# A change to a kernel

A Trainium2 kernel in raw Bass. Each change is traced through the code before it is run; then its result is given, and at the end why.

## The inputs

From the reference program:

~~~python
D_MODEL = 1024
BATCH = 1
SEQ = 1024
DEPTH = 2
S5_WIDTH = 256
S5_GROUP = 16
S5_GROUPS = S5_WIDTH // S5_GROUP
S5_STATE = 64
S5_DT_MIN = 0.001
S5_DT_MAX = 0.1
DSA_HEADS = 8
DSA_HEAD_DIM = 64
DSA_WIDTH = DSA_HEADS * DSA_HEAD_DIM
DSA_KV_DIM = 64
IDX_HEADS = 4
IDX_DIM = 64
DSA_TOPK_MAX = 256
Q_BLOCK = 128
RET_HEADS = 4
RET_HEAD_DIM = 64
RET_WIDTH = RET_HEADS * RET_HEAD_DIM
RET_CHUNK = 128
ROPE_BASE = 10000.0
REL_BUCKETS = 32
REL_MAX_DIST = 128
D_FF = ((8 * D_MODEL // 3 + 255) // 256) * 256
MIX_WIDTH = S5_WIDTH + DSA_WIDTH + RET_WIDTH
IN_SPLITS = (S5_WIDTH,
             DSA_WIDTH, DSA_KV_DIM, DSA_KV_DIM,
             IDX_HEADS * IDX_DIM, IDX_DIM, IDX_HEADS,
             RET_WIDTH, RET_WIDTH, RET_WIDTH, RET_WIDTH)
IN_WIDTH = sum(IN_SPLITS)
RMS_EPS = 1e-6
GN_EPS = 1e-6
NEG_INF = -1e30
kernel_name = "hybrid_s5_dsa_retention_trunk"
_drawn_inputs = setup_inputs
def setup_inputs(seed: int = 0) -> dict:
    key = jax.random.key(seed)
    ks = jax.random.split(key, 24)
    f32 = jnp.float32
    nrm = lambda k, s: jax.random.normal(k, s, f32)
    G, N, P = S5_GROUPS, S5_STATE, S5_GROUP
    lo, hi = math.log(S5_DT_MIN), math.log(S5_DT_MAX)
    return {
        "x": nrm(ks[0], (BATCH, SEQ, D_MODEL)),
        "w_in": nrm(ks[1], (DEPTH, D_MODEL, IN_WIDTH)) * D_MODEL ** -0.5,
        "w_out": nrm(ks[2], (DEPTH, MIX_WIDTH, D_MODEL)) * MIX_WIDTH ** -0.5,
        "norm_mix": 1.0 + 0.02 * nrm(ks[3], (DEPTH, D_MODEL)),
        "ssm_a_re": -0.5 + 0.01 * nrm(ks[4], (DEPTH, G, N)),
        "ssm_a_im": math.pi * jnp.arange(N, dtype=f32)[None, None, :] + 0.01 * nrm(ks[5], (DEPTH, G, N)),
        "ssm_log_dt": lo + (hi - lo) * jax.random.uniform(ks[6], (DEPTH, G), f32),
        "ssm_b_re": nrm(ks[7], (DEPTH, G, N, P)) * (2.0 * P) ** -0.5,
        "ssm_b_im": nrm(ks[8], (DEPTH, G, N, P)) * (2.0 * P) ** -0.5,
        "ssm_c_re": nrm(ks[9], (DEPTH, G, P, N)) * (2.0 * N) ** -0.5,
        "ssm_c_im": nrm(ks[10], (DEPTH, G, P, N)) * (2.0 * N) ** -0.5,
        "ssm_d": nrm(ks[11], (DEPTH, G, P)),
        "ssm_glu_w": nrm(ks[12], (DEPTH, S5_WIDTH, S5_WIDTH)) * S5_WIDTH ** -0.5,
        "ssm_glu_b": 0.01 * nrm(ks[13], (DEPTH, S5_WIDTH)),
        "rel_bias": 0.5 * nrm(ks[14], (REL_BUCKETS, DSA_HEADS)),
        "ret_gn": 1.0 + 0.02 * nrm(ks[15], (DEPTH, RET_WIDTH)),
        "norm_ffn": 1.0 + 0.02 * nrm(ks[16], (DEPTH, D_MODEL)),
        "w_ffn_in": nrm(ks[17], (DEPTH, D_MODEL, 2 * D_FF)) * D_MODEL ** -0.5,
        "w_ffn_out": nrm(ks[18], (DEPTH, D_FF, D_MODEL)) * D_FF ** -0.5,
        "norm_final": 1.0 + 0.02 * nrm(ks[19], (D_MODEL,)),
    }
def setup_inputs(seed=0):
    import zlib
    import numpy as np
    out = dict(_drawn_inputs(seed))
    spreads = {}
    factors = {'ssm_a_re': 64.0,
     'ssm_a_im': 24.32,
     'ssm_log_dt': 200.0,
     'ssm_b_re': 32.616,
     'ssm_b_im': 33.512,
     'ssm_c_re': 32.768,
     'ssm_c_im': 33.16,
     'ssm_glu_b': 64.0,
     'ret_gn': 5.481,
     'norm_final': 22.936,
     'norm_ffn': 3.91}
    for name, (base, spread) in spreads.items():
        noise = np.random.default_rng([zlib.crc32(name.encode()), seed]).standard_normal(out[name].shape)
        drawn = base * np.exp(spread * noise) if base else spread * noise
        out[name] = __import__('jax').numpy.asarray(drawn.astype(out[name].dtype))
    for name, factor in factors.items():
        out[name] = (out[name] * factor).astype(out[name].dtype)
    return out
~~~

## The kernel

This version passes the check below. Parts that the changes do not touch are left out, as marked.

~~~python
from contextlib import ExitStack
import numpy as np
import concourse.bass as bass
from concourse import mybir
ALU = mybir.AluOpType
ACTF = mybir.ActivationFunctionType
F32 = mybir.dt.float32
F32R = mybir.dt.float32r
AX_X = mybir.AxisListType.X
ds = bass.ds
P = 128
T, D, DEPTH = 1024, 1024, 2
HALF = 512
KT = D // P
TT = HALF // P
# ... lines 16 to 19 left out
ROUNDS = TOPK // 8
# ... lines 21 to 25 left out
EPS = 1e-6
# ... lines 27 to 32 left out
U_VW, U_K, U_IK, U_IQ, U_RET, U_Q, N_PROJ = 2, 3, 4, 5, 7, 15, 19
# ... lines 34 to 58 left out
def weave(main, side, first=0, last=None):
    last = len(main) if last is None else last
    total = sum(cost(s) for s in side) or 1.0
    out, n, spent = [], 0, 0.0
    for i, unit in enumerate(main):
        out.append(unit)
        share = 0.0 if i < first else min(1.0, (i + 1 - first) / (last - first)) * total
        while n < len(side) and spent + cost(side[n]) / 2 <= share:
            spent += cost(side[n])
            out.append(side[n])
            n += 1
    return out + side[n:]
def blend(steps, others):
    out, n = [], 0
    for i, step in enumerate(steps):
        out.append(step)
        while n < len(others) and (n + 1) * len(steps) <= (i + 1) * len(others):
            out.append(others[n])
            n += 1
    return out + others[n:]
def rounds(b, first=0, last=ROUNDS):
    return [("round", b, r) for r in range(first, last)]
def retention_steps(l, h, first=0, last=14):
    return [("retention", l, h, s) for s in range(first, last)]
# ... lines 83 to 88 left out
def plan():
    counter = [0]
    def window(kind, l, h):
        n = {"proj": N_PROJ, "mixout": N_OUT, "ffn": len(FFN)}[kind]
        u = counter[0]
# ... lines 94 to 109 stand in the diff
    out += weave(main[:15], blend(retention_steps(0, 0, 4) + s5, rounds(3)), 2)
    side = [s for b in range(TT) for s in attend_steps(0, 0, b)] + [("attend_end", 0, 0, s) for s in range(2)]
    out += weave(main[15:], side, 0, 12)
    def late(l):
        sc = score_steps(l, 1)
        side = sc[:3] + blend(retention_steps(l, 1, 0, 2) + sc[3:] + retention_steps(l, 1, 2), rounds(4))
        for b in range(TT, NB):
            side += blend(attend_steps(l, 1, b), rounds(b + 1) if b + 1 < NB else [])
        return side + [("attend_end", l, 1, s) for s in range(2)]
    def mix_and_ffn(l, h, side, lead=()):
        mix = window("mixout", l, h)
        ffn = window("ffn", l, h)
        n_mix = round(len(side) * 9 / (9 + len(ffn) - 10))
# ... lines 123 to 140 stand in the diff
    side += blend(attend_steps(1, 0, 1), rounds(3, 16))
    for b in range(2, TT):
        side += attend_steps(1, 0, b)
    side += [("attend_end", 1, 0, s) for s in range(2)]
    out += weave(ffn, side, 0, len(ffn) - 10)
    out += norm()
    main = window("proj", 1, 1)
    out += [("fillnorm", "xs", 1, main[0][-1]), ("dma", "swap_x", main[0][-1])]
# ... lines 149 to 156 stand in the diff
PLAN = plan()
GEMMS = {"proj": N_PROJ, "mixout": N_OUT, "ffn": len(FFN)}
# ... lines 159 to 161 left out
def unit_width(u):
    kind, _, _, i = UNIT[u]
    return P * FF_CHUNKS[FFN[i][1]] if kind == "ffn" and FFN[i][0] == "down" else 1024
# ... lines 165 to 177 left out
    def add(self, sem, n=1):
        self.count[sem] = self.count.get(sem, 0) + n
        return self.count[sem]
    def now(self, sem):
        return self.count.get(sem, 0)
# ... lines 183 to 217 left out
def build_trunk(nc, x, w_in, w_out, norm_mix, a_re, a_im, log_dt, b_re, b_im, c_re, c_im, ssm_d, glu_w,
                glu_b, rel_bias, ret_gn, norm_ffn, w_ffn_in, w_ffn_out, norm_final, const, out, at):
    ctx = ExitStack()
    with ctx:
        def sb(name, shape, dt=F32, where=None):
            return (where or ctx).enter_context(nc.sbuf_tensor(name, shape, dt))
# ... lines 224 to 228 left out
        ident, ones = table("ident"), table("ones")
# ... lines 230 to 236 left out
        xs = sb("xs", [P, KT, HALF])
# ... lines 238 to 244 left out
        tmp = sb("tmp", [P, 4, HALF])
        ssq = sb("ssq", [P, HALF])
        with ExitStack() as place:
            a_hi = sb("a_hi", [P, 6, HALF], F32R, place)
            a_lo = sb("a_lo", [P, 6, HALF], F32R, place)
        area = sb("area", [P, 6144])
        mixed = sb("mixed", [P, 3072])
        scratch = sb("scratch", [P, 6144])
        gains = sb("gains", [P, 2 * DEPTH, KT])
        gn_row = sb("gn_row", [P, 256])
        s5p = sb("s5p", [P, 64, 8])
        s5_glu = sb("s5_glu", [P, 2, 256])
        s5_col = sb("s5_col", [P, 2, 2])
        s5_ct = sb("s5_ct", [P, 2, 8, 32])
        s5_bb = sb("s5_bb", [P, 2, 8, 16])
# ... lines 260 to 265 stand in the diff
        rsum = sb("rsum", [P, HEADS])
        rinv = sb("rinv", [P, HEADS])
        gsum = sb("gsum", [P, 4, TT * RH])
        state = sb("state", [P, 2, 2, 64])
# ... lines 270 to 274 left out
        gate, atmp = tmp[:, 2, :], tmp[:, 3, :]
        xa = area[:, 0:4096].rearrange("p (k c) -> p k c", k=KT)
# ... lines 277 to 313 left out
        x_dram = nc.dram_tensor("x_half", [2, P, KT * HALF], F32).ap()
        bias_dram = nc.dram_tensor("bias_rows", [HEADS, P, 384], F32).ap()
        def bank(group, a=0, b=None):
            first, n = GROUPS[group]
            return psum[:, first * 512 + a:first * 512 + (n * 512 if b is None else b)]
        def mix_source(h, k):
            cols = slice(h * HALF, (h + 1) * HALF)
            return uy[:, k, cols] if k < 2 else ao[:, k - 2, :] if k < 6 else ret_o[:, k - 6, :]
        def w_lo(u, n=1024):
# ... lines 323 to 329 stand in the diff
                 "relu_ready", "score_added", "mask_ready", "mask0_ready", "mask1_ready", "logits_c", "logits_d",
                 "nmax_ready", "p_ready", "turned_c", "turned_d", "ptc_ready", "ptd_ready", "values_ready",
# ... lines 332 to 340 left out
        sems = {n: ctx.enter_context(nc.semaphore(n)) for n in names}
# ... lines 342 to 349 left out
        def _(eng):
            st = Counts()
            def load(u):
# ... lines 353 to 358 left out
                dst = w_raw[:, u % 3, 0:unit_width(u)].rearrange("p (k c) -> p k c", c=width)
# ... lines 360 to 388 left out
                for src in sources:
                    w = src.shape[-1]
                    eng.dma_start(dst[:, :, a:a + w], src).then_inc(sems[f"raw_loaded{u % 3}"], 16)
                    a += w
            def params(l):
                def par(dst, src):
                    eng.dma_start(dst, src, allow_slow_non_contiguous=True).then_inc(sems["params_loaded"], 16)
# ... lines 396 to 404 left out
            def load_s5(l):
                def par(dst, src):
                    eng.dma_start(dst, src).then_inc(sems["s5_loaded"], 16)
# ... lines 408 to 413 left out
            def store_group(g, h):
                eng.dma_start(x_tiles(h, 4 * g, 4 * g + 4), xs[:, 4 * g:4 * g + 4, :]).then_inc(sems[f"x_out{g}"], 16)
                st.add(f"x_out{g}", 16)
            def load_group(g, h):
                eng.wait_ge(sems[f"x_out{g}"], st.now(f"x_out{g}"))
                eng.dma_start(xs[:, 4 * g:4 * g + 4, :], x_tiles(h, 4 * g, 4 * g + 4)).then_inc(sems[f"x_in{g}"], 16)
# ... lines 420 to 422 left out
            for dst, src in ((gains[:, 0:DEPTH, :], norm_mix.rearrange("l (k p) -> p l k", p=P)),
                             (gains[:, DEPTH:2 * DEPTH, :], norm_ffn.rearrange("l (k p) -> p l k", p=P))):
                eng.dma_start(dst, src, allow_slow_non_contiguous=True).then_inc(sems["const_loaded"], 16)
# ... lines 426 to 435 left out
            for step in PLAN:
                what = step[0]
                if what in GEMMS:
# ... lines 439 to 443 left out
                    if kind == "ffn" and i and FFN[i - 1][0] == "down":
                        st.add("x_added")
                        _, c, m = FFN[i - 1]
                        if c == LAST_CHUNK:
# ... lines 448 to 451 left out
                            if h == 0 and m == KT - 1:
                                if l == 0:
                                    eng.wait_ge(sems["x1_stored"], 16)
                                eng.wait_ge(sems["square_ready"], st.now("square_ready"))
                                for g in range(2):
                                    load_group(g, 1)
                                if l == 0:
                                    eng.wait_ge(sems["unit_done"], u)
                                    eng.dma_start(xa, x_tiles(0, 0, KT)).then_inc(sems["xa_loaded"], 16)
# ... lines 461 to 473 left out
                elif step[:2] == ("dma", "store_x1_first"):
                    eng.wait_ge(sems["boot_dve"], TT)
                    eng.wait_ge(sems["boot_act"], TT)
                    eng.dma_start(x_tiles(1, 0, KT), xa).then_inc(sems["x1_stored"], 16)
# ... lines 478 to 483 left out
                elif step[:2] == ("dma", "swap_x"):
                    eng.wait_ge(sems["norm_tmp"], st.now("norm_tmp"))
# ... lines 486 to 489 left out
                elif step[:2] == ("dma", "load_final"):
                    eng.dma_start(x_final, x_tiles(0, 0, KT)).then_inc(sems["final_loaded"], 16)
                    eng.dma_start(gain_row, norm_final.rearrange("(o c) -> o c", o=1).to_broadcast([P, D])).then_inc(
# ... lines 493 to 501 left out
        def _(eng):
# ... lines 503 to 510 left out
            def tile_lo(k, src):
                n = st.add("h_hi_ready")
                if k % 2 == 0:
                    eng.wait_ge(sems["h_hi_ready"], n)
                    eng.tensor_tensor(h_lo[:, k, :], src, h_hi[:, k, :].bitcast(F32), ALU.subtract).then_inc(
# ... lines 516 to 522 stand in the diff
                    eng.tensor_tensor(ssq[:, :], ssq[:, :], tmp[:, m % 2, :], ALU.add).then_inc(sems["ssq_added"], 1)
                    st.add("ssq_added")
            def masks(l, h, b, j):
# ... lines 526 to 551 left out
            for step in PLAN:
                what = step[0]
                if what == "fillnorm":
                    if step[2:] == (0, 0):
                        weight_lo(0)
                    for k in range(KT):
                        tile_lo(k, tmp[:, k % 4, :])
                elif what == "fillmix":
                    for k in range(KT):
                        tile_lo(k, mix_source(step[2], k))
                elif what in GEMMS:
                    kind, l, h, i, u = step
                    if i < GEMMS[kind]:
                        weight_lo(u + 1)
                    if kind == "mixout" and i:
                        add_square(i - 1)
                    if kind == "ffn" and i:
                        did, c, f = FFN[i - 1]
                        if did == "up":
                            if (l, h, c, f) == (0, 0, 0, 0):
                                eng.wait_ge(sems["q_moved"], 16)
                            eng.wait_ge(sems["a_hi_ready"], st.add("a_hi_ready"))
                            eng.tensor_tensor(a_lo[:, f, :], atmp, a_hi[:, f, :].bitcast(F32), ALU.subtract).then_inc(
                                sems["a_lo_ready"], 1)
                        if did == "down" and c == LAST_CHUNK:
                            add_square(f)
# ... lines 578 to 586 left out
        def _(eng):
            st = Counts()
            act = eng.activation
            def prep(u):
                if u >= UNITS:
                    return
                n = unit_width(u)
                if u >= 2:
                    eng.wait_ge(sems["unit_done"], u - 1)
                eng.wait_ge(sems[f"raw_loaded{u % 3}"], LOADED[u])
                act(w_hi[:, u % 2, 0:n], w_raw[:, u % 3, 0:n], ACTF.Copy).then_inc(sems["hi_ready"], 1)
# ... lines 598 to 603 stand in the diff
                else:
                    if m == 1:
                        eng.wait_ge(sems["h_lo_pool"], st.now("h_lo_pool"))
                        eng.wait_ge(sems["h_lo_dve"], st.now("h_lo_dve"))
# ... lines 608 to 614 stand in the diff
                g = unit_bank("proj", j)
                cols = slice(h * HALF, (h + 1) * HALF)
                if U_RET <= j < U_Q:
                    if j in (U_RET + 3, U_Q - 1):
                        a = 0 if j < U_RET + 4 else 2
                        eng.wait_ge(sems["unit_done"], u)
                        for t in (0, 2):
                            act(r_in[:, t, a:a + 2, :].rearrange("p a c -> p (a c)"), bank(RET_BANKS[t]), ACTF.Copy).then_inc(
                                sems["rin_act"], 1)
                    return
                if j < U_VW:
                    dst = uy[:, j, cols]
                elif j == U_VW:
                    dst = gate
                elif j in (U_K, U_IK):
                    dst = (kT if j == U_K else ikT)[:, cols]
                elif j < U_RET:
                    dst = iqT[:, j - U_IQ, :]
                else:
                    dst = (q_next if (l, h) == (0, 1) else qT)[:, j - U_Q, :]
                eng.wait_ge(sems["unit_done"], u)
                act(dst, bank(g), ACTF.Copy, scale=DH ** -0.5 if j == U_K else 1.0).then_inc(sems["proj_out"], 1)
            def proj(l, h, i, u):
# ... lines 638 to 641 left out
                if i == U_VW + 2:
                    eng.wait_ge(sems["vw_turned"], st.add("vw_turned"))
                    act(vw[:, TT * h:TT * (h + 1), :], bank("E").rearrange("p (t c) -> p t c", t=TT), ACTF.Copy).then_inc(
                        sems["vw_ready"], 1)
            def mixout(l, h, i, u):
                if i < N_OUT:
                    prep(u + 1)
                if i:
                    st.add("x_added")
                    square(i - 1, xs[:, i - 1, :])
            def ffn(l, h, i, u):
                did, c, f = FFN[i - 1] if i else (None, 0, 0)
                if did == "gate":
                    eng.wait_ge(sems["unit_done"], u)
                    if st.now("atmp_ready"):
                        eng.wait_ge(sems["atmp_ready"], st.now("atmp_ready"))
                    act(gate, bank(unit_bank("ffn", i - 1)), ACTF.Silu).then_inc(sems["gate_ready"], 1)
                if i < len(FFN):
                    prep(u + 1)
                if did == "up":
                    eng.wait_ge(sems["atmp_ready"], st.add("atmp_ready"))
                    act(a_hi[:, f, :], atmp, ACTF.Copy).then_inc(sems["a_hi_ready"], 1)
# ... lines 664 to 672 left out
            def boot(t):
                put, done = boot_blocks(t)
                if put is not None:
                    eng.wait_ge(sems[f"xtok_loaded{put}"], 16)
                    if put == TT:
                        eng.wait_ge(sems["diag_ready"], 1)
                        eng.wait_ge(sems["h_lo_pool"], KT // 2)
                        eng.wait_ge(sems["h_lo_dve"], KT // 2)
                    if st.now("tok_ready"):
                        eng.wait_ge(sems["tok_ready"], st.now("tok_ready"))
                    st.add("tok_ready")
                    act(tmp[:, 0:2, :].rearrange("p a c -> p (a c)"), xtok[put], ACTF.Square,
                        accum_out=tok4[:, put % TT:put % TT + 1]).then_inc(sems["tok_ready"], 1)
                if done is not None:
                    st.add("boot_turned")
                    if done % 2:
                        eng.wait_ge(sems["boot_turned"], st.now("boot_turned"))
# ... lines 690 to 700 stand in the diff
                    act(s5p[:, 3, :], s5p[:, 2, :], ACTF.Exp).then_inc(sems["dt_ready"], 1)
                if s == 1:
# ... lines 703 to 705 left out
                    act(mag, adt, ACTF.Exp)
                    act(mag8, adt, ACTF.Exp, scale=float(S5_STEPS))
                    act(sin1, ang, ACTF.Sin)
                    act(cos1, cosarg, ACTF.Sin).then_inc(sems["trig_ready"], 1)
            def s5(l, s):
                hh, r = (0, s) if s < 6 else (1, s - 6)
                if s in (6, 12):
                    eng.wait_ge(sems["y_full"], st.add("y_full"))
                    act(uy[:, s // 6 - 1, :].rearrange("p (c j) -> p j c", j=8),
                        bank("C").rearrange("p (j c) -> p j c", j=8), ACTF.Gelu_apprx_tanh).then_inc(sems["y_ready"], 1)
                if s < 12 and r == 1:
                    for c, g in enumerate("CD"):
                        eng.wait_ge(sems[f"v_turned_{g.lower()}"], st.add(f"v_turned_{g.lower()}"))
                        act(Vt[:, :, c, :], bank(g).rearrange("p (m s) -> p m s", m=8), ACTF.Copy).then_inc(
                            sems[f"vt_{g.lower()}"], 1)
                if s < 12 and r == 3:
                    eng.wait_ge(sems["v_full"], st.add("v_full"))
                    for q in range(4):
                        o = 512 * (q % 2)
                        act(Ht[:, :, q, :], bank("CD"[q // 2], o, o + 256).rearrange("p (c s) -> p c s", c=2),
                            ACTF.Copy).then_inc(sems["ht_ready"], 1)
                if s == 13:
                    for n, g in enumerate("CD"):
                        eng.wait_ge(sems[f"glu_{g.lower()}"], st.add(f"glu_{g.lower()}"))
                        for m in range(2):
                            act(Z2[:, m, n * HALF:(n + 1) * HALF], bank(g, m * 512, m * 512 + 512), ACTF.Sigmoid,
                                bias=s5_col[:, 1, m:m + 1]).then_inc(sems["sig_ready"], 1)
            def scores(l, h, s):
# ... lines 734 to 736 left out
                for g in "CD":
                    eng.wait_ge(sems[f"dots_{g.lower()}"], st.add(f"dots_{g.lower()}"))
                    act(bank(g, 0, NK[b]), bank(g, 0, NK[b]), ACTF.Relu).then_inc(sems["relu_ready"], 1)
            def turned_out(at_, nk):
                for r, g in enumerate("cd"):
                    eng.wait_ge(sems[f"turned_{g}"], st.add(f"turned_{g}"))
                    act(at_.probT[:, r, 0:nk], bank("CD"[r], 0, nk), ACTF.Copy).then_inc(sems[f"pt{g}_ready"], 1)
            def row_factors(at_):
                eng.wait_ge(sems["rows_full"], st.add("rows_full"))
                act(at_.spread, bank("F"), ACTF.Copy).then_inc(sems["rbc_ready"], 1)
# ... lines 747 to 766 left out
            def retention(l, h, s):
                if s == 3:
# ... lines 769 to 774 left out
                    act(rqT, bank("C").rearrange("p (a c) -> p a c", a=2), ACTF.Copy).then_inc(sems["rq_ready"], 1)
                    eng.wait_ge(sems["rk_turned"], st.add("rk_turned"))
                    act(rkT, bank("D").rearrange("p (a c) -> p a c", a=2), ACTF.Copy).then_inc(sems["rk_ready"], 1)
                if 5 <= s <= 8:
# ... lines 779 to 781 left out
                    for r in range(2):
                        ins = act(out4[:, :, r, :], bank("C", 512 * r, 512 * r + 128).rearrange("p (a e) -> p a e", a=2),
                                  ACTF.Copy)
                    ins.then_inc(sems["o_out"], 1)
                if s == 9:
                    eng.wait_ge(sems["rin_dve"], st.add("rin_dve", 4))
                    act(r_in[:, :, 3, :], r_in[:, :, 3, :], ACTF.Silu).then_inc(sems["silu_ready"], 1)
                if s == 10:
                    eng.wait_ge(sems["gvar_ready"], st.add("gvar_ready"))
                    act(gsum[:, 2, :], gsum[:, 2, :], ACTF.Sqrt).then_inc(sems["gstd_ready"], 1)
# ... lines 792 to 807 stand in the diff
                    else:
                        eng.wait_ge(sems["unit_done"], step[3])
                    for k in range(KT):
                        eng.wait_ge(sems["norm_tmp"], st.add("norm_tmp"))
                        tile_hi(k, tmp[:, k % 4, :])
# ... lines 813 to 826 left out
                elif what == "bias" and step[1] == 1:
                    eng.wait_ge(sems["bias_full"], 1)
                    act(brow, bank("F", 0, 384)[0:HEADS, :], ACTF.Copy).then_inc(sems["brow_ready"], 1)
# ... lines 830 to 841 left out
        @block.vector
        def _(eng):
# ... lines 844 to 849 stand in the diff
            def add_x(m, g):
                st.add("x_added")
                tt(xs[:, m, :], xs[:, m, :], bank(g), ADD).then_inc(sems["x_added"], 1)
            def tile_lo(k, src):
                n = st.add("h_hi_ready")
                if k % 2:
                    eng.wait_ge(sems["h_hi_ready"], n)
                    tt(h_lo[:, k, :], src, h_hi[:, k, :].bitcast(F32), SUB).then_inc(sems["h_lo_dve"], 1)
            def boot(t):
                _, done = boot_blocks(t)
                if done is not None:
                    st.add("boot_turned")
                    if done % 2 == 0:
                        eng.wait_ge(sems["boot_turned"], st.now("boot_turned"))
# ... lines 864 to 885 stand in the diff
                if gain == 0 and src == "xa":
                    eng.wait_ge(sems["boot_act"], TT)
                if gain and src == "xa":
                    eng.wait_ge(sems["xa_loaded"], 16)
                if st.now("ssq_added"):
                    eng.wait_ge(sems["ssq_added"], st.now("ssq_added"))
                for k in (0, 1, 2, 3, -1, 4, 5, -3, 6, 7, -5, -7):
                    if k >= 0:
# ... lines 894 to 896 left out
                        stt(tmp[:, k % 4, :], x_[:, k, :], gains[:, gain, k:k + 1], bank("F"), MUL, MUL).then_inc(
                            sems["norm_tmp"], 1)
                    else:
                        eng.wait_ge(sems["h_hi_ready"], st.now("h_hi_ready") - k + 1)
                        tt(h_lo[:, -k, :], tmp[:, -k % 4, :], h_hi[:, -k, :].bitcast(F32), SUB).then_inc(
# ... lines 902 to 917 left out
            def mixout(l, h, i, u):
                if i:
                    m = i - 1
                    eng.wait_ge(sems["unit_done"], u)
# ... lines 922 to 928 stand in the diff
                if did == "up":
                    eng.wait_ge(sems["unit_done"], u)
# ... lines 931 to 934 left out
                    tt(atmp, bank(g), gate, MUL).then_inc(sems["atmp_ready"], 1)
                elif did == "down":
# ... lines 937 to 943 stand in the diff
                                st.add("h_lo_pool", KT // 2)
                                st.add("h_lo_dve", KT // 2)
# ... lines 946 to 964 left out
            def top_round(b, r):
# ... lines 966 to 970 left out
                if r == ROUNDS - 1:
                    ts(score[b], score[b], TAKEN, MASKED, ALU.not_equal, MUL).then_inc(sems["mask_ready"], 1)
# ... lines 973 to 977 left out
            def block_out(at_, b):
# ... lines 979 to 981 left out
                tt(ao[:, :, o:o + P], bank("E").rearrange("p (a c) -> p a c", a=PAIRS),
                   at_.spread.rearrange("p (a c) -> p a c", a=PAIRS), MUL).then_inc(sems["mat_ready"], 1)
# ... lines 984 to 1004 left out
            def retention(l, h, s):
# ... lines 1006 to 1021 left out
                if s == 2:
                    tt(x1, x1, tb, SUB)
                    tt(x2, x2, ta, ADD).then_inc(sems["rot_ready"], 1)
# ... lines 1025 to 1064 left out
                if s == 10:
# ... lines 1066 to 1068 left out
                    eng.reciprocal(gsum[:, 2, :], gsum[:, 3, :]).then_inc(sems["gvar_ready"], 1)
# ... lines 1070 to 1088 left out
            def s5_set(l, s):
                if s == 0:
# ... lines 1091 to 1101 left out
                    ts(cosarg, t3, -1.0, float(np.pi / 2), MUL, ADD).then_inc(sems["angle_ready"], 1)
# ... lines 1103 to 1153 left out
            def s5(l, s):
# ... lines 1155 to 1215 left out
                if r == 2:
# ... lines 1217 to 1220 left out
                    stt(Kt[:, 0, :], ident, s5_col[:, 0, hh:hh + 1], Kt[:, 0, :], MUL, ADD).then_inc(sems["kt_ready"], 1)
# ... lines 1222 to 1239 left out
                if r == 5:
# ... lines 1241 to 1248 left out
                    tt(Gt[:, 1, :, 1:P], x4[0], x4[1], ADD).then_inc(sems["hprev_ready"], 1)
            def final(h, t):
                if not 1 <= t <= TT:
                    return
# ... lines 1253 to 1260 stand in the diff
                    eng.wait_ge(sems[f"out_stored{n % 3}"], 16 * (n // 3))
                stt(otok[n % 3], bank(g), tokf[:, h, t - 1:t], gain_row, MUL, MUL).then_inc(sems["final_out"], 1)
            for step in PLAN:
# ... lines 1264 to 1273 stand in the diff
                    fillmix(step[2])
                elif what == "proj":
# ... lines 1276 to 1278 left out
                elif what == "ffn":
                    ffn(*step[1:])
                elif what == "s5_set":
                    s5_set(*step[1:])
# ... lines 1283 to 1297 left out
        def _(eng):
# ... lines 1299 to 1302 left out
            def mm(out_, lhsT, rhs, start, stop):
                return eng.matmul(out_, lhsT, rhs, start=start, stop=stop, skip_group_check=True)
            def take(*groups):
                for g in groups:
                    for sem, n in kept.pop(g, ()):
                        eng.wait_ge(sems[sem], n)
            def leave(g, sem, n=1):
                kept[g] = [(sem, st.add(sem, n))]
            def unit(g, u, sem):
# ... lines 1312 to 1315 left out
                if fresh[0]:
                    fresh[0] = False
                    for k in range(KT):
                        eng.wait_ge(sems["h_hi_ready"], st.add("h_hi_ready"))
# ... lines 1320 to 1332 left out
                leave(g, sem)
            def ret_unit(i, u):
# ... lines 1335 to 1337 left out
                for t, g in enumerate(RET_BANKS):
                    if j == 0:
                        take(g)
                    cols = slice(t * P, (t + 1) * P)
# ... lines 1342 to 1368 left out
            def ffn(l, h, i, u):
# ... lines 1370 to 1397 left out
            def boot(t):
# ... lines 1399 to 1405 left out
                take(g)
                for k in range(KT):
                    ins = eng.transpose(bank(g, k * P, (k + 1) * P), xtok[put][:, k * P:(k + 1) * P], ident)
# ... lines 1409 to 1424 stand in the diff
                    eng.wait_ge(sems["s5_loaded"], 128 * (l + 1))
                    take("E")
# ... lines 1427 to 1431 left out
                    leave("E", "sct_ready")
# ... lines 1433 to 1568 left out
            def retention(l, h, s):
                def small(c):
                    cols = slice(c * P, (c + 1) * P)
# ... lines 1572 to 1578 left out
                if s == 2:
                    eng.wait_ge(sems["rot_ready"], st.add("rot_ready"))
                    for i, (g, sem, after) in enumerate((("C", "rq_turned", "rq_ready"), ("D", "rk_turned", "rk_ready"))):
# ... lines 1582 to 1631 left out
            def final(h, t):
# ... lines 1633 to 1640 left out
                take(g)
                for k in range(KT):
                    ins = eng.transpose(bank(g, k * P, (k + 1) * P), (x_final, xs)[h][:, k, t * P:(t + 1) * P], ident)
                ins.then_inc(sems["final_turned"], 1)
                leave(g, "final_out")
            for step in PLAN:
                what = step[0]
                if what == "boot":
# ... lines 1649 to 1656 stand in the diff
                    fresh[0] = True
                elif what == "proj":
                    proj(*step[1:])
                elif what == "mixout":
                    mixout(*step[1:])
                elif what == "ffn":
                    ffn(*step[1:])
                elif what == "bias" and step[1] == 0:
                    eng.wait_ge(sems["rel_loaded"], 32)
                    take("F")
                    mm(bank("F", 0, 384)[0:HEADS, :], rel_b[:, :], buckets, True, True).then_inc(sems["bias_full"], 1)
# ... lines 1668 to 1703 left out
~~~

## The check

Each version is built for the chip and then run in the instruction-level simulator with its race detector on. The run must end, and the outputs must be finite and agree with the reference within bounds. A version can fail by a data race, a semaphore race, a deadlock, NaN or inf, wrong values, a read of memory that it has not written, or a refusal by the build. The simulator fills memory that was never written with NaN and refuses most reads of bytes that still belong to an earlier tile. The race detector takes semaphore waits and drains, with what follows from them, as order. Queue order serves between TensorE's matmuls and transposes, except in the row-tile case below; on another engine it does not order a compute instruction's write after an earlier compute instruction's read, whatever the distance. It also counts as data races, when nothing orders them, two engines on one PSUM bank and 32-partition quadrant, reads included; two matmuls from different row tiles of one tiling mode into one bank and quadrant; and two Pool instructions in which different Q7 cores both read or both write the same 16 partitions, the cores being counted from each operand's start partition. A wait on an engine's compute instruction covers its earlier compute instructions. Most reads of SBUF or PSUM bytes last written under another tensor's name are refused, padding included.

## Change 1, to the kernel above

~~~diff
--- before.py
+++ after.py
@@ -94,16 +94,16 @@
         counter[0] += n
         return [(kind, l, h, i, u + i) for i in range(n + 1)]
     def norm():
-        return [("sums",), ("rstd", None), ("spread",)]
+        return [("sums",), ("root",)]
     out = [("boot", t) for t in range(TT + 1)]
-    out += [("rstd", "boot"), ("spread",), ("fillnorm", "xs", 0, 0)]
+    out += [("spread",), ("root",), ("fillnorm", "xs", 0, 0)]
     main = window("proj", 0, 0)
     side = [("boot", t) for t in range(TT + 1, NB + 2)] + [("bias", s) for s in range(3)]
     side += [("s5_set", 0, s) for s in range(5)]
     out += weave(main[:8], side)
     sc = score_steps(0, 0)
     out += weave(main[8:16], sc[:3] + blend(rounds(2, 0, 20), sc[3:]))
-    out += weave(main[16:], [("rstd", "boot"), ("spread",)] + blend(retention_steps(0, 0, 0, 4), rounds(2, 20)))
+    out += weave(main[16:], [("spread",), ("root",)] + blend(retention_steps(0, 0, 0, 4), rounds(2, 20)))
     main = window("proj", 0, 1)
     out += [("fillnorm", "xa", 0, main[0][-1]), ("dma", "store_x1_first", main[0][-1]), ("dma", "load_bias", 0)]
     s5 = [("s5", 0, s) for s in range(14)]
@@ -123,18 +123,18 @@
         got = [] if h else [("fillmix", l, h, mix[0][-1])]
         got += mix[:1] + list(lead) + weave(mix[1:], side[:n_mix])
         side = side[n_mix:]
-        got += [("sums",)] + side[:1] + [("rstd", None)] + side[1:2] + [("spread",)] + side[2:3]
-        got += [("fillnorm", "xs", DEPTH + l, ffn[0][-1])] + weave(ffn, side[3:], 0, len(ffn) - 10)
+        got += [("sums",)] + side[:1] + [("root",)] + side[1:2]
+        got += [("fillnorm", "xs", DEPTH + l, ffn[0][-1])] + weave(ffn, side[2:], 0, len(ffn) - 10)
         return got
     out += mix_and_ffn(0, 0, late(0))
     main = window("mixout", 0, 1)
-    out += main[:1] + [("sums",)] + weave(main[1:], [("rstd", None), ("spread",), ("dma", "params1", 0)])
+    out += main[:1] + [("sums",), ("root",)] + weave(main[1:], [("dma", "params1", 0)])
     main = window("proj", 1, 0)
     out += [("fillnorm", "xa", 1, main[0][-1])]
-    side = [("dma", "s5_load1", 0), ("sums",)]
-    out += weave(main[:8], side + [("s5_set", 1, s) for s in range(5)] + [("rstd", None)])
+    side = [("dma", "s5_load1", 0)]
+    out += weave(main[:8], side + [("s5_set", 1, s) for s in range(5)])
     sc = score_steps(1, 0)
-    out += weave(main[8:], sc[:3] + blend(rounds(2), sc[3:]) + [("spread",)])
+    out += weave(main[8:], sc[:3] + blend(rounds(2), sc[3:]) + norm())
     ffn = window("ffn", 0, 1)
     out += [("fillnorm", "xs", DEPTH, ffn[0][-1])]
     side = blend(retention_steps(1, 0), rounds(3, 0, 16)) + attend_steps(1, 0, 0)
@@ -149,8 +149,8 @@
     out += weave(main, [("s5", 1, s) for s in range(14)], 2)
     out += mix_and_ffn(1, 0, late(1))
     side = [("final", 0, t) for t in range(TT + 2)]
-    out += mix_and_ffn(1, 1, side, [("dma", "load_final", 0), ("sums",), ("rstd", "final0")])
-    out += [("sums",), ("rstd", "final1")]
+    out += mix_and_ffn(1, 1, side, [("dma", "load_final", 0), ("token_sums", 0)])
+    out += [("token_sums", 1)]
     out += [("final", 1, t) for t in range(TT + 2)]
     assert counter[0] == UNITS
     return out
@@ -260,6 +260,7 @@
         rel_b = sb("rel_b", [BUCKETS, HEADS])
         top8 = sb("top8", [P, 8])
         act_one = sb("act_one", [P, 1])
+        eps_col = sb("eps_col", [P, 1])
         tok4 = sb("tok4", [P, TT])
         tokf = sb("tokf", [P, 2, TT])
         nmax = sb("nmax", [P, HEADS])
@@ -323,7 +324,7 @@
             return low[:, u % 3, 0:n]
         names = ["ident_loaded", "const_loaded", "rel_loaded", "params_loaded", "s5_loaded", "raw_loaded0", "raw_loaded1",
                  "raw_loaded2", "hi_ready", "weights_ready", "unit_done", "boot_turned", "boot_dve", "boot_act",
-                 "tok_ready", "mean_ready", "rstd_ready", "diag_ready", "spread_ready", "norm_tmp", "h_hi_ready",
+                 "tok_ready", "rows_ready", "rstd_ready", "diag_ready", "root_ready", "factor_ready", "eps_ready", "norm_tmp", "h_hi_ready",
                  "h_lo_pool", "h_lo_dve", "square_ready", "ssq_added", "sums_ready", "proj_out", "rin_act",
                  "rin_dve", "vw_turned", "vw_ready", "bias_full", "brow_ready", "bias_stored", "bias_loaded",
                  "dt_ready", "angle_ready", "trig_ready", "sc_turned", "sct_ready", "dots_c", "dots_d",
@@ -516,7 +517,7 @@
                         sems["h_lo_pool"], 1)
             def add_square(m):
                 n = st.add("square_ready")
-                if m:
+                if 0 < m < KT - 1:
                     eng.wait_ge(sems["square_ready"], n)
                     if m > 1:
                         eng.wait_ge(sems["ssq_added"], st.now("ssq_added"))
@@ -598,6 +599,8 @@
             def square(m, tile):
                 eng.wait_ge(sems["x_added"], st.now("x_added"))
                 if m == 0:
+                    if st.now("rows_ready"):
+                        eng.wait_ge(sems["rows_ready"], st.now("rows_ready"))
                     if st.now("sums_ready"):
                         eng.wait_ge(sems["sums_ready"], st.now("sums_ready"))
                     act(ssq[:, :], tile, ACTF.Square).then_inc(sems["square_ready"], 1)
@@ -608,7 +611,7 @@
                     if m > 2:
                         eng.wait_ge(sems["ssq_added"], st.now("ssq_added") - 1)
                     act(tmp[:, m % 2, :], tile, ACTF.Square).then_inc(sems["square_ready"], 1)
-                    st.add("ssq_added")
+                    st.add("ssq_added", int(m < KT - 1))
             def tile_hi(k, src):
                 act(h_hi[:, k, :], src, ACTF.Copy).then_inc(sems["h_hi_ready"], 1)
             def evict_proj(l, h, j, u):
@@ -690,11 +693,14 @@
                         c = (done % TT) * P
                         act((xs, xa)[done // TT][:, :, c:c + P], bank("D").rearrange("p (k c) -> p k c", k=KT),
                             ACTF.Copy).then_inc(sems["boot_act"], 1)
-            def rstd(which):
+            def root():
                 act(act_one[:, :], ones[:, 0:1], ACTF.Sqrt)
-                eng.wait_ge(sems["mean_ready"], st.add("mean_ready"))
-                dst = tokf[:, int(which[-1]), :] if which in ("final0", "final1") else tok4[:, :]
-                act(dst, tok4[:, :], ACTF.Sqrt).then_inc(sems["rstd_ready"], 1)
+                eng.wait_ge(sems["rows_ready"], st.add("rows_ready"))
+                act(bank("F"), bank("F"), ACTF.Sqrt, scale=1.0 / D, bias=eps_col[:, 0:1]).then_inc(sems["root_ready"], 1)
+            def token_sums(h):
+                act(act_one[:, :], ones[:, 0:1], ACTF.Sqrt)
+                eng.wait_ge(sems["sums_ready"], st.add("sums_ready"))
+                act(tok4[:, :], bank("F", 0, TT), ACTF.Sqrt, scale=1.0 / D, bias=eps_col[:, 0:1]).then_inc(sems["rstd_ready"], 1)
             def s5_set(l, s):
                 if s == 0:
                     eng.wait_ge(sems["params_loaded"], 160 * (l + 1))
@@ -792,16 +798,17 @@
                 if s == 13:
                     eng.wait_ge(sems["ro_turned"], st.add("ro_turned"))
                     act(ret_o, bank("C").rearrange("p (a c) -> p a c", a=2), ACTF.Copy).then_inc(sems["ret_ready"], 1)
+            eng.wait_ge(sems["eps_ready"], 1)
             for t in range(1, TT, 2):
                 eng.dma_start(xtok[t], x[0, t * P:(t + 1) * P, :]).then_inc(sems[f"xtok_loaded{t}"], 16)
             for step in PLAN:
                 what = step[0]
                 if what == "boot":
                     boot(step[1])
-                elif what == "sums":
-                    st.add("sums_ready")
-                elif what == "rstd":
-                    rstd(step[1])
+                elif what == "root":
+                    root()
+                elif what == "token_sums":
+                    token_sums(step[1])
                 elif what == "fillnorm":
                     if step[2:] == (0, 0):
                         prep(0)
@@ -844,6 +851,7 @@
             st = Counts()
             tt, ts, stt = eng.tensor_tensor, eng.tensor_scalar, eng.scalar_tensor_tensor
             MUL, ADD, SUB, MAX = ALU.mult, ALU.add, ALU.subtract, ALU.max
+            eng.memset(eps_col[:, :], EPS).then_inc(sems["eps_ready"], 1)
             def link(ins):
                 ins.then_inc(sems["dve_chain"], 1)
                 eng.wait_ge(sems["dve_chain"], st.add("dve_chain"))
@@ -864,22 +872,18 @@
                         c = (done % TT) * P
                         eng.tensor_copy((xs, xa)[done // TT][:, :, c:c + P],
                                         bank("C").rearrange("p (k c) -> p k c", k=KT)).then_inc(sems["boot_dve"], 1)
-            def rstd(which):
-                if which == "boot":
-                    eng.wait_ge(sems["tok_ready"], st.add("tok_ready", TT))
-                    link(ts(tok4[:, :], tok4[:, :], 1.0 / D, EPS, MUL, ADD))
-                else:
-                    eng.wait_ge(sems["sums_ready"], st.add("sums_ready"))
-                    link(ts(tok4[:, :], bank("F", 0, TT), 1.0 / D, EPS, MUL, ADD))
-                eng.reciprocal(tok4[:, :], tok4[:, :]).then_inc(sems["mean_ready"], 1)
-                st.add("rstd_ready")
             def spread():
-                eng.wait_ge(sems["rstd_ready"], st.now("rstd_ready"))
+                eng.wait_ge(sems["tok_ready"], st.add("tok_ready", TT))
                 tt(gate.rearrange("p (t c) -> p t c", t=TT), ident.unsqueeze(1).broadcast_to([P, TT, P]),
                    tok4[:, :].unsqueeze(2).broadcast_to([P, TT, P]), MUL).then_inc(sems["diag_ready"], 1)
+            def token_sums(h):
+                eng.wait_ge(sems["rstd_ready"], st.add("rstd_ready"))
+                link(eng.reciprocal(tokf[:, h, :], tok4[:, :]))
             def fillnorm(src, gain):
                 x_ = xs if src == "xs" else xa
-                eng.wait_ge(sems["spread_ready"], st.add("spread_ready"))
+                eng.wait_ge(sems["root_ready"], st.add("root_ready"))
+                eng.reciprocal(bank("F"), bank("F")).then_inc(sems["factor_ready"], 1)
+                eng.wait_ge(sems["factor_ready"], st.add("factor_ready"))
                 if gain == 0 and src == "xs":
                     eng.wait_ge(sems["const_loaded"], 48)
                     eng.wait_ge(sems["boot_act"], TT // 2)
@@ -922,7 +926,7 @@
                     if (l, h) != (0, 0) and m % 4 == 0:
                         eng.wait_ge(sems[f"x_in{m // 4}"], st.add(f"x_in{m // 4}", 16))
                     add_x(m, unit_bank("mixout", m))
-                    st.add("ssq_added", int(m > 0))
+                    st.add("ssq_added", int(0 < m < KT - 1))
             def ffn(l, h, i, u):
                 did, c, f = FFN[i - 1] if i else (None, 0, 0)
                 g = unit_bank("ffn", i - 1)
@@ -937,7 +941,7 @@
                     eng.wait_ge(sems["unit_done"], u)
                     add_x(f, g)
                     if c == LAST_CHUNK:
-                        st.add("ssq_added", int(f > 0))
+                        st.add("ssq_added", int(0 < f < KT - 1))
                         if h == 0:
                             tile_lo(f, mix_source(1, f))
                             if f == KT - 1:
@@ -1253,8 +1257,6 @@
                 n = TT * h + t - 1
                 g = "CD"[n % 2]
                 eng.wait_ge(sems["final_turned"], st.add("final_turned"))
-                if t == 1:
-                    eng.wait_ge(sems["rstd_ready"], st.now("rstd_ready"))
                 if n == 0:
                     eng.wait_ge(sems["final_loaded"], 32)
                 if n >= 3:
@@ -1264,10 +1266,10 @@
                 what = step[0]
                 if what == "boot":
                     boot(step[1])
-                elif what == "rstd":
-                    rstd(step[1])
                 elif what == "spread":
                     spread()
+                elif what == "token_sums":
+                    token_sums(step[1])
                 elif what == "fillnorm":
                     fillnorm(*step[1:3])
                 elif what == "fillmix":
@@ -1409,16 +1411,26 @@
                 ins.then_inc(sems["boot_turned"], 1)
                 leave(g, "boot_act" if put % 2 else "boot_dve")
             def sums():
-                eng.wait_ge(sems["ssq_added"], st.add("ssq_added", KT - 1))
+                eng.wait_ge(sems["ssq_added"], st.add("ssq_added", KT - 2))
+                take("F")
+                mm(bank("F"), ones, ssq[:, :], True, False)
+                eng.wait_ge(sems["square_ready"], st.add("square_ready", KT))
+                mm(bank("F"), ones, tmp[:, (KT - 1) % 2, :], False, True).then_inc(sems["rows_ready"], 1)
+                leave("F", "norm_tmp", KT)
+            def token_sums():
+                eng.wait_ge(sems["ssq_added"], st.add("ssq_added", KT - 2))
+                eng.wait_ge(sems["square_ready"], st.add("square_ready", KT))
                 take("F")
                 for t in range(TT):
-                    ins = mm(bank("F", t, t + 1), ssq[:, t * P:(t + 1) * P], ones[:, 0:1], True, True)
+                    cols = slice(t * P, (t + 1) * P)
+                    mm(bank("F", t, t + 1), ssq[:, cols], ones[:, 0:1], True, False)
+                    ins = mm(bank("F", t, t + 1), tmp[:, (KT - 1) % 2, cols], ones[:, 0:1], False, True)
                 ins.then_inc(sems["sums_ready"], 1)
-                leave("F", "mean_ready")
+                leave("F", "rstd_ready")
             def spread():
                 eng.wait_ge(sems["diag_ready"], st.add("diag_ready"))
                 take("F")
-                mm(bank("F"), ones, gate, True, True).then_inc(sems["spread_ready"], 1)
+                mm(bank("F"), ones, gate, True, True).then_inc(sems["rows_ready"], 1)
                 leave("F", "norm_tmp", KT)
             def s5_set(l, s):
                 if s == 0:
@@ -1649,8 +1661,8 @@
                     boot(step[1])
                 elif what == "sums":
                     sums()
-                elif what == "rstd":
-                    st.add("mean_ready", int(step[1] == "boot"))
+                elif what == "token_sums":
+                    token_sums()
                 elif what == "spread":
                     spread()
                 elif what in ("fillnorm", "fillmix"):
~~~

### Trace

1. Hunks in order.
- plan: `norm()` becomes sums, root. Boot becomes spread, root. Sums and root follow `main[:1]` in mixout(0,1). The side list of proj(1,0) loses its sums, and `norm()` is woven into `main[8:]`. The last phases use `token_sums`.
- New SBUF buffer `eps_col`, 4 bytes per partition.
- Semaphores: `mean_ready` and `spread_ready` go; `rows_ready`, `root_ready`, `factor_ready` and `eps_ready` come.
- Pool: `add_square` skips m = 7.
- ScalarE: `square` waits on `rows_ready`, and the `ssq_added` tally skips m = 7. `root` and `token_sums` replace `rstd`, and an `eps_ready` wait is added.
- VectorE: the `eps_col` memset, `spread` on `tok_ready`, a reciprocal of bank F in `fillnorm`, tallies of 6 per phase, and no `rstd_ready` wait in `final`.
- TensorE: `sums` and `token_sums` also read `tmp[:, (KT - 1) % 2, :]`, that is `tmp[:, 1, :]`.

2. Is `eps_col` written before use? VectorE runs `eng.memset(eps_col[:, :], EPS).then_inc(sems["eps_ready"], 1)`, and ScalarE runs `eng.wait_ge(sems["eps_ready"], 1)` before its PLAN loop. It is, and under the name `eps_col`.

3. Is the bank F chain ordered? TensorE's `rows_ready` leads to ScalarE's in-place Sqrt, `root_ready`, VectorE's in-place reciprocal, `factor_ready` and the stt. Each link has its wait. ScalarE and VectorE may both read PSUM and write 4-byte words there, so the operands are legal. The next TensorE write takes F through `leave("F", "norm_tmp", KT)`, so it follows the eight stt reads. `rows_ready` counts match too: boot adds 1 per spread, each sums adds 1, and each root consumes 1.

4. Tallies of `ssq_added`. Pool increments at m = 1..6. ScalarE adds 6 per phase, VectorE adds 6 under `0 < m < KT - 1`, and TensorE waits for `KT - 2` = 6. For ScalarE at m = 3, the count is 2 and it waits for 1, the add of m = 1, which used `tmp[:, 1]`. At m = 7 the count is 6 and it waits for 5, the add of m = 5, again in `tmp[:, 1]`. The loop reuses its two slots properly, and `square_ready` is 8 per phase on both sides.

5. Accumulation in `token_sums`: column t gets start True, then start False, before column t+1 starts. By the Trainium skill's page on PSUM, a starting matmul clears the written bits of the whole bank but not its data. Each column is already finished when the next clears them, so all four sums survive.

6. Does the boot `spread` overwrite `gate` (`tmp[:, 2]`) too early? The first one has only `tok_ready` to respect. The second comes in the weave of `main[16:]`, after score steps and rounds on VectorE whose inputs come from TensorE work later than the vw transposes. The exact waits of those steps are left out, but no printed line shows a fault.

7. The new lifetime: the last square is no longer added to `ssq`. It sits in `tmp[:, 1, :]` from `square(7)` until sums. Who else writes `tmp[:, 1]` in between?
- mix_and_ffn: the sums step comes right after the mixout window and before `fillnorm`. `fillnorm` waits `root_ready`, which follows `rows_ready`, so the order holds.
- ffn(0,0) into mixout(0,1): sums stands after `main[:1]`. The following `square(0)` waits `rows_ready`, so `square(1)` overwrites `tmp[:, 1]` afterwards. It holds.
- ffn(1,0) into mixout(1,1): `token_sums(0)` is in the lead, and `square(0)` waits `sums_ready`. It holds.

8. The remaining case is mixout(0,1) into ffn(0,1). The PLAN reads: mixout(0,1) i = 0, sums, root (for the ffn(0,0) squares), i = 1..8, then `("fillnorm", "xa", 1, ...)`, then proj(1,0), and only near the end of that the `norm()` meant for `("fillnorm", "xs", DEPTH, ...)`. So `square(7)` of mixout(0,1) must survive a whole `fillnorm` of the other half. That `fillnorm` runs `stt(tmp[:, k % 4, :], ...)` for k = 0..7, and k = 1 and k = 5 both write `tmp[:, 1, :]`.

9. Is the k = 1 write ordered after ScalarE's `square(7)`? VectorE at i = 8 runs `add_x(7)`, which increments `x_added`. ScalarE waits for that and then starts `act(tmp[:, m % 2, :], tile, ACTF.Square)` into `tmp[:, 1]`. VectorE goes on to `fillnorm`:
- `root_ready` comes from the root placed before i = 1, long before `square(7)`.
- `factor_ready` is VectorE's own.
- The `xa_loaded` wait of 16 belongs to a load issued in ffn(0,0).
- `ssq_added` at its current count covers m = 6 only, because of `int(0 < m < KT - 1)`. Pool's add of m = 6 follows `square_ready` of square 6, not of square 7.

Formerly that same wait included Pool's add of m = 7, which had waited for square 7. Nothing printed replaces it. Lines 894 to 896 are left out and could hold a slot-reuse wait. The printed `h_hi_ready` wait comes with k = -1, after k = 0..3, and ScalarE's h_hi tile 0 depends on `norm_tmp` of k = 0. The printed lines therefore leave two writes of `tmp[:, 1]` unordered, ScalarE's square 7 and VectorE's k = 1.

10. What if timing puts square 7 first? TensorE's late sums waits `square_ready`, which is satisfied, then multiplies ones by `tmp[:, 1]`. That slot now holds the normalised tile k = 5 of the xa half. The proj units wait `h_hi_ready`, so this read is ordered after the k = 5 write, but the value is wrong. The row sum has seven squared tiles out of eight plus a signed sum of 128 unrelated values. The mean falls by about an eighth, the factor rises by about 7 %, and the gated ffn(0,1) roughly doubles that relative error. Positive squares dominate the sum, so NaN is unlikely.

11. Is there a deadlock from holding F longer? In mixout(0,1) only `("dma", "params1", 0)` is woven in, and the `fillnorm` needs no TensorE step on F. In mix_and_ffn two side steps now lie between sums and `fillnorm`. Which banks they take is left out, and nothing printed shows F.

12. Weighing. One misplaced lifetime gives two faults: the unordered pair of writes on `tmp[:, 1, :]` at the start of `fillnorm("xa", 1)`, and the wrong sum read later in proj(1,0). The race is met first, in time and by the detector, which needs only the missing order. Wrong values is the fallback, should an unseen line order the two writes. The forecast is a data race between ScalarE's square 7 and VectorE's normalised tile 1.

Verdict before the run: it fails with a data race (chance of passing: 3 in 100).

### Result

The version failed with a data race.

~~~text
RaceCondition: Single-core race (core 0)
WRITE(tmp) without proper synchronization with prior op WRITE(tmp) which is Activation instruction #503, but this WRITE is only synchronized with Activation instructions through #502.
Prior Instruction I-3640 : ACT Activation wait:S[ssq_added]>=17 out=[dt.float32@tmp_set+512:[[2048, 128], [1, 512]]] in=[dt.float32@xs_set+3584:[[4096, 128], [1, 512]], 0, 1, 0] func=ActivationFunctionType.Square  update:S[square_ready]++1
Current Instruction I-7526 : DVE TensorScalarPtr out=[dt.float32@tmp_set+512:[[2048, 128], [1, 512]]] in=[dt.float32@area_set+512:[[6144, 128], [1, 512]], dt.float32@gains_set+9:[[32, 128], [1, 1]], dt.float32@psum_set+3584:[[4096, 128], [1, 512]]] op0=AluOpType.mult reverse0=False op1=AluOpType.mult reverse1=False apply_transpose=False is_tensor_scalar_addr=False is_scalar_tensor_tensor=True is_tensor_tensor_scan=False negate_second_output=False  update:S[norm_tmp]++1
~~~

## Trying a fix

Steps 8 and 9 found this: DVE I-7526 is the `stt` of k = 1 into `tmp+512`, ACT I-3640 (#503) is `square(7)` of mixout(0,1), and order reaches only #502. That one deferred phase must fold its last square into `ssq` before `fillnorm`.

~~~diff
--- before.py
+++ after.py
@@ -135,5 +135,5 @@
     out += weave(main[:8], side + [("s5_set", 1, s) for s in range(5)])
     sc = score_steps(1, 0)
-    out += weave(main[8:], sc[:3] + blend(rounds(2), sc[3:]) + norm())
+    out += weave(main[8:], sc[:3] + blend(rounds(2), sc[3:]) + [("sums", "added"), ("root",)])
     ffn = window("ffn", 0, 1)
     out += [("fillnorm", "xs", DEPTH, ffn[0][-1])]
@@ -318,4 +318,6 @@
             first, n = GROUPS[group]
             return psum[:, first * 512 + a:first * 512 + (n * 512 if b is None else b)]
+        def square_end(l, h):
+            return KT if (l, h) == (0, 1) else KT - 1
         def mix_source(h, k):
             cols = slice(h * HALF, (h + 1) * HALF)
@@ -516,7 +518,7 @@
                     eng.tensor_tensor(h_lo[:, k, :], src, h_hi[:, k, :].bitcast(F32), ALU.subtract).then_inc(
                         sems["h_lo_pool"], 1)
-            def add_square(m):
+            def add_square(m, end=KT - 1):
                 n = st.add("square_ready")
-                if 0 < m < KT - 1:
+                if 0 < m < end:
                     eng.wait_ge(sems["square_ready"], n)
                     if m > 1:
@@ -566,5 +568,5 @@
                         weight_lo(u + 1)
                     if kind == "mixout" and i:
-                        add_square(i - 1)
+                        add_square(i - 1, square_end(l, h))
                     if kind == "ffn" and i:
                         did, c, f = FFN[i - 1]
@@ -597,5 +599,5 @@
                 eng.wait_ge(sems[f"raw_loaded{u % 3}"], LOADED[u])
                 act(w_hi[:, u % 2, 0:n], w_raw[:, u % 3, 0:n], ACTF.Copy).then_inc(sems["hi_ready"], 1)
-            def square(m, tile):
+            def square(m, tile, end=KT - 1):
                 eng.wait_ge(sems["x_added"], st.now("x_added"))
                 if m == 0:
@@ -612,5 +614,5 @@
                         eng.wait_ge(sems["ssq_added"], st.now("ssq_added") - 1)
                     act(tmp[:, m % 2, :], tile, ACTF.Square).then_inc(sems["square_ready"], 1)
-                    st.add("ssq_added", int(m < KT - 1))
+                    st.add("ssq_added", int(m < end))
             def tile_hi(k, src):
                 act(h_hi[:, k, :], src, ACTF.Copy).then_inc(sems["h_hi_ready"], 1)
@@ -652,5 +654,5 @@
                 if i:
                     st.add("x_added")
-                    square(i - 1, xs[:, i - 1, :])
+                    square(i - 1, xs[:, i - 1, :], square_end(l, h))
             def ffn(l, h, i, u):
                 did, c, f = FFN[i - 1] if i else (None, 0, 0)
@@ -927,5 +929,5 @@
                         eng.wait_ge(sems[f"x_in{m // 4}"], st.add(f"x_in{m // 4}", 16))
                     add_x(m, unit_bank("mixout", m))
-                    st.add("ssq_added", int(0 < m < KT - 1))
+                    st.add("ssq_added", int(0 < m < square_end(l, h)))
             def ffn(l, h, i, u):
                 did, c, f = FFN[i - 1] if i else (None, 0, 0)
@@ -1411,10 +1413,14 @@
                 ins.then_inc(sems["boot_turned"], 1)
                 leave(g, "boot_act" if put % 2 else "boot_dve")
-            def sums():
-                eng.wait_ge(sems["ssq_added"], st.add("ssq_added", KT - 2))
+            def sums(added):
+                eng.wait_ge(sems["ssq_added"], st.add("ssq_added", KT - 1 if added else KT - 2))
                 take("F")
-                mm(bank("F"), ones, ssq[:, :], True, False)
-                eng.wait_ge(sems["square_ready"], st.add("square_ready", KT))
-                mm(bank("F"), ones, tmp[:, (KT - 1) % 2, :], False, True).then_inc(sems["rows_ready"], 1)
+                if added:
+                    st.add("square_ready", KT)
+                    mm(bank("F"), ones, ssq[:, :], True, True).then_inc(sems["rows_ready"], 1)
+                else:
+                    mm(bank("F"), ones, ssq[:, :], True, False)
+                    eng.wait_ge(sems["square_ready"], st.add("square_ready", KT))
+                    mm(bank("F"), ones, tmp[:, (KT - 1) % 2, :], False, True).then_inc(sems["rows_ready"], 1)
                 leave("F", "norm_tmp", KT)
             def token_sums():
@@ -1661,5 +1667,5 @@
                     boot(step[1])
                 elif what == "sums":
-                    sums()
+                    sums(len(step) > 1)
                 elif what == "token_sums":
                     token_sums()
~~~

In mixout(0,1) Pool adds all seven squares, so the `ssq_added` wait before `fillnorm` covers square 7 and its read; the late sums reads only `ssq`. The four engines' tallies all count 7 there and 6 elsewhere. The left-out `cost` must accept the longer step. A second fault may still show: the side steps now between sums and `fillnorm` likely include attention steps, which may take bank F. Chance of passing: 72 in 100.

The patched version passed the check.

The pass confirms that counting the seventh add in mixout(0,1) orders VectorE's `stt` after `square(7)`; the patched version was not run on a chip. The patch cures the fault. The try's "must fold" is too strict: another cure would serve if it ordered VectorE's write after `square(7)` and also kept the square's bytes until the late `sums` had read them. It gives up the change's shortcut in that one phase, where Pool again adds the last square. The forecast's fear of bank F rested on left-out side steps and did not come true. No printed line shows another place to mend.

## Why change 1 failed

The deciding rule is the check's own: semaphore waits, with what follows from them, are the order between engines. The Trainium skill's overview likewise calls unsynced access a real hazard. Before change 1, VectorE's `ssq_added` wait reached Pool's add of m = 7, and that add had waited for the square. A chip is harmed: even with the square first, the late `sums` reads an overwritten slot. The run stopped at the race, so no run showed wrong values.

The trace in hindsight. Step 9 decided it, with step 8 supplying the misplaced lifetime. The result confirms the pair and settles the doubt about left-out lines 894 to 896: no wait there orders it.

Step 8 is false in "The remaining case is mixout(0,1) into ffn(0,1)". Two more were untested: ffn(0,1) into `out += norm()`, and ffn(1,1) into `("token_sums", 1)`. Both follow their window at once, so they hold.

Step 11's "nothing printed shows F" is too strong: `row_factors`, one of ScalarE's attention helpers, reads `bank("F")` in the printed code. Which steps fall between sums and `fillnorm` is not printed for `mix_and_ffn` of (0,0) and (1,0). For (1,1) the whole side list is `final` steps, and VectorE's printed `g = "CD"[n % 2]` gives their banks, so "Which banks they take is left out" is false there.

Step 6 rested on left-out waits, step 11 on unseen banks, and step 10's claim about tile k = 5 on unseen users of `tmp`. Step 10's second fault, the late sum over an overwritten slot, is absent from the patched version, whose `("sums", "added")` step reads only `ssq`.

To carry over. When a change drops the last increment of a counted chain and leaves its operand in a rotating buffer, check each phase for a refill of that buffer before the delayed read, and which waits lost the dropped increment's cover.
